# A change to a kernel

A Trainium2 kernel in Tile. Each change is traced through the code before it is run; then its result is given, and at the end why.

## The inputs

From the reference program:

~~~python
D_MODEL = 1024
BATCH = 1
SEQ = 1024
DEPTH = 2
GRID_W = 64
CTX_LEN = 256
HEAD_DIM = 64
CONV_W = 256
CONV_GROUPS = 4
CONV_K = 3
RET_HEADS = 6
RET_W = RET_HEADS * HEAD_DIM
NA_HEADS = 6
NA_W = NA_HEADS * HEAD_DIM
MIX_W = CONV_W + RET_W + NA_W
RET_CHUNK = 128
WIN_H = 8
WIN_W = 16
ROPE_BASE = 10000.0
LN_EPS = 1e-5
DEEPNORM_ALPHA = (2 * DEPTH) ** 0.25
DEEPNORM_BETA = (8 * DEPTH) ** -0.25
PROJ_SPLITS = (RET_W, RET_W, NA_W, NA_W,
               RET_W, RET_W, NA_W, NA_W,
               CONV_W, CONV_W, CONV_W, CONV_W)
PROJ_W = sum(PROJ_SPLITS)
KV_W = 2 * RET_W + 2 * NA_W
kernel_name = 'hybrid_conv_retention_natten_dit'
F32 = jnp.float32
_drawn_inputs = setup_inputs
def setup_inputs(seed: int = 0) -> dict:
    key = jax.random.key(seed)
    ks = jax.random.split(key, 14)
    nrm = jax.random.normal
    x = nrm(ks[0], (BATCH, SEQ, D_MODEL), F32)
    c = nrm(ks[1], (BATCH, D_MODEL), F32)
    ctx = nrm(ks[2], (BATCH, CTX_LEN, D_MODEL), F32)
    c_ctx = nrm(ks[3], (D_MODEL,), F32)
    w_mod = nrm(ks[4], (DEPTH, D_MODEL, 3 * D_MODEL), F32) * (0.5 * D_MODEL ** -0.5)
    b_mod = 0.01 * nrm(ks[5], (DEPTH, 3 * D_MODEL), F32)
    w_in = nrm(ks[6], (DEPTH, D_MODEL, PROJ_W), F32) * (D_MODEL ** -0.5)
    conv_w = nrm(ks[7], (DEPTH, CONV_K, CONV_W), F32) * (CONV_K ** -0.5)
    conv_b = 0.01 * nrm(ks[8], (DEPTH, CONV_W), F32)
    gamma = 1.0 - 2.0 ** (-5.0 - np.arange(RET_HEADS))
    decay_init = np.log(gamma / (1.0 - gamma)).astype(np.float32)
    ret_decay = jnp.asarray(decay_init)[None, None, :] + 0.1 * nrm(ks[9], (DEPTH, 2, RET_HEADS), F32)
    na_rpb = 0.05 * nrm(ks[10], (DEPTH, NA_HEADS, 2 * WIN_H - 1, 2 * WIN_W - 1), F32)
    w_out = nrm(ks[11], (DEPTH, MIX_W, D_MODEL), F32) * (DEEPNORM_BETA * MIX_W ** -0.5)
    ln_g = 1.0 + 0.01 * nrm(ks[12], (DEPTH, D_MODEL), F32)
    ln_b = 0.01 * nrm(ks[13], (DEPTH, D_MODEL), F32)
    return {'x': x, 'c': c, 'ctx': ctx, 'c_ctx': c_ctx, 'w_mod': w_mod, 'b_mod': b_mod,
            'w_in': w_in, 'conv_w': conv_w, 'conv_b': conv_b, 'ret_decay': ret_decay,
            'na_rpb': na_rpb, 'w_out': w_out, 'ln_g': ln_g, 'ln_b': ln_b}
def setup_inputs(seed=0):
    import zlib
    import numpy as np
    out = dict(_drawn_inputs(seed))
    spreads = {}
    factors = {'ctx': 4.059,
     'c_ctx': 3.09,
     'b_mod': 8.0,
     'conv_b': 59.599,
     'na_rpb': 200.0,
     'ln_g': 4.059,
     'ln_b': 3.871}
    for name, (base, spread) in spreads.items():
        noise = np.random.default_rng([zlib.crc32(name.encode()), seed]).standard_normal(out[name].shape)
        drawn = base * np.exp(spread * noise) if base else spread * noise
        out[name] = __import__('jax').numpy.asarray(drawn.astype(out[name].dtype))
    for name, factor in factors.items():
        out[name] = (out[name] * factor).astype(out[name].dtype)
    return out
~~~

## The kernel

This version passes the check below. Parts that the changes do not touch are left out, as marked.

~~~python
import math
from contextlib import ExitStack
import numpy as np
import concourse.bass as bass
import concourse.tile as tile
from concourse import mybir
from concourse._compat import with_exitstack
F = mybir.dt.float32
R = mybir.dt.float32r
AF = mybir.ActivationFunctionType
ALU = mybir.AluOpType
AX = mybir.AxisListType
PSUM = bass.MemoryType.PSUM
DRAM = bass.MemoryType.DRAM
DM, SEQ, CTX, DEPTH = 1024, 1024, 256, 2
TOK = SEQ + CTX
KC = DM // 128
HD = 64
ALPHA = (2 * DEPTH) ** 0.25
EPS = 1e-5
GRP = ((0, 512), (512, 512), (1024, 256))
C_RK, C_RV, C_NK, C_NV, C_RQ, C_RG, C_NQ, C_NG = [384 * i for i in range(8)]
C_CH, C_CB, C_CG, C_CZ = [3072 + 256 * i for i in range(4)]
Y_CONV, Y_RET, Y_NA = (0, 6), (1, 2, 3), (4, 5, 7)
W_OUT_ROWS = (0, 2, 3, 4, 5, 6, 1, 7)
NEG, LOW = -1.0e30, -3.0e38
RPB_W, RPB_LEN, RPB_RUN = 32, 992, 504
LAG = 2
def f32(ap):
    return ap.bitcast(F)
class Order:
    def __init__(self):
        self.t = 0.0
        self.side = []
        self.inside = False
    def start(self, gen):
        job = [gen, self.t]
        self.side.append(job)
        return job
    def step(self, job):
        self.inside = True
        try:
            wait = next(job[0])
            job[1] = self.t + wait
        except StopIteration:
            self.side.remove(job)
        self.inside = False
    def poll(self):
        if self.inside:
            return
        while True:
            due = [j for j in self.side if j[1] <= self.t]
            if not due:
                return
            self.step(due[0])
    def until(self, cond):
        while not cond():
            self.t = max(self.t, min(j[1] for j in self.side))
            self.poll()
    def finish(self, job):
        self.until(lambda: job not in self.side)
@with_exitstack
def backbone(ctx: ExitStack, tc: tile.TileContext, io):
    nc = tc.nc
    pe, act, dve, pool, sp = nc.tensor, nc.scalar, nc.vector, nc.gpsimd, nc.sync
    od = Order()
    def mm(out, lhsT, rhs, start, stop, cost):
        pe.matmul(out, lhsT, rhs, start=start, stop=stop)
        od.t += cost
        od.poll()
    const = ctx.enter_context(tc.tile_pool(name="const", bufs=1))
    wring = ctx.enter_context(tc.tile_pool(name="wring", bufs=5))
    hpool = ctx.enter_context(tc.tile_pool(name="hpool", bufs=1))
    psum = ctx.enter_context(tc.tile_pool(name="psum", bufs=1, space=PSUM))
    dram = ctx.enter_context(tc.tile_pool(name="dram", bufs=1, space=DRAM))
    def bank(tag, bufs):
        return psum.tile([128, 512], F, tag=tag, bufs=bufs, name=f"ps_{tag}")
# ... lines 78 to 81 left out
    def load_const(name, shape):
        t = const.tile(shape, F, name=f"c_{name}")
        sp.dma_start(t, io[name])
        return t
    cT = load_const("cT", [128, KC, 2])
    ident = None
    ones = const.tile([128, 128], F, name="c_ones")
    dve.memset(ones, 1.0)
    mhalf = const.tile([128, 8], F, name="mhalf")
    pool.memset(mhalf, -0.5)
    zero = const.tile([128, 1], F, name="zero")
    pool.memset(zero, 0.0)
    th = const.tile([128, KC, 2], F, name="c_th")
    act.activation(th, cT, AF.Tanh, scale=0.5)
    cs = const.tile([128, KC, 32], F, name="c_silu")
    dve.memset(cs, 0.0)
    c2 = const.tile([128, KC, 2], F, name="c_2silu")
    dve.scalar_tensor_tensor(c2, th, 1.0, cT, ALU.add, ALU.mult)
    dve.tensor_scalar(cs[:, :, 0:2], c2, 0.5, None, ALU.mult)
    def transpose(out, in_):
        pe.transpose(out, in_, ident[:in_.shape[0], :in_.shape[0]])
        od.t += 109
        od.poll()
    class Mod:
        def __init__(self, l):
            self.l = l
            self.bT = const.tile([128, 24], F, tag="bT", bufs=2, name="bT")
            sp.dma_start(self.bT, io["b_modT"][l])
            self.tab = const.tile([128, 24, 2], F, tag="mods", bufs=2, name="mods")
        def load(self, alloc, c0, w):
            out = []
            for hf in range(2):
                t = alloc()
                sp.dma_start(t, io["w_mod"][self.l, hf * 512:(hf + 1) * 512, c0:c0 + w]
                             .rearrange("(k p) c -> p k c", p=128))
                out.append(t)
            return out
        def product(self, dst, tiles, w, hf):
            for j in range(4):
                mm(dst[32 * j:32 * j + 32, :w], cs[:, 4 * hf + j, :], tiles[hf][:, j, :],
                   hf == 0, hf == 1, 80 * w // 128)
        def columns(self, ps, bank, parts):
            n = sum(k for _, k, _ in parts)
            m2 = const.tile([128, 512], F, tag="m2", name="m2")
# ... lines 126 to 130 left out
            for o, k, blk in parts:
                t = const.tile([128, 4, 2], F, tag="msum", bufs=2, name="msum")
# ... lines 133 to 136 left out
        def add_bias(self, t, k, blk):
            dve.scalar_tensor_tensor(
                self.tab[:, blk:blk + k, :], t, 1.0 if 8 <= blk < 16 else 0.0,
                self.bT[:, blk:blk + k].unsqueeze(2).to_broadcast([128, k, 2]),
                ALU.add, ALU.add)
        def background(self, blocks, tmp):
            def load(blk, kk):
                t = tmp.tile([128, 256], F, tag="wm", bufs=4, name="wm")
                sp.dma_start(t, io["w_mod"][self.l, kk * 128:(kk + 1) * 128,
                                            blk * 128:blk * 128 + 256])
                return t
# ... lines 148 to 150 left out
            for i, (blk, kk) in enumerate(todo):
# ... lines 152 to 154 left out
                if kk == 0:
                    acc = const.tile([128, 2, 256], F, tag="m2", name="acc")
# ... lines 157 to 163 left out
                if kk == KC - 1:
# ... lines 165 to 170 left out
                    m = const.tile([128, 2, 2], F, tag="msum", bufs=2, name="msum")
# ... lines 172 to 175 left out
    def split_lo(lo, raw, hi):
        flip[0] += 1
        eng = pool if flip[0] % 4 == 0 else dve
        eng.tensor_tensor(lo, raw, f32(hi), ALU.subtract)
    def wraw():
        return wring.tile([128, 512], F, tag="wr", bufs=3, name="wr")
    def split(raw, nm):
        hi = wring.tile([128, 512], R, tag="wh", name=nm + "h")
        lo = wring.tile([128, 512], R, tag="wl", name=nm + "l")
        act.copy(hi, raw)
        split_lo(lo, raw, hi)
        return hi, lo
    def w_cols(l, c0):
        t = [w_half(l, c0, hf) for hf in range(2)]
        return lambda kk, i: t[kk // 4][i][:, (kk % 4) * 128:(kk % 4 + 1) * 128]
    def w_half(l, c0, hf):
        raw = wraw()
        sp.dma_start(raw.rearrange("p (k c) -> p k c", c=128),
                     io["w_in"][l, hf * 512:(hf + 1) * 512, c0:c0 + 128]
                     .rearrange("(k p) c -> p k c", p=128))
        return split(raw, "w")
    def w_pair(l, ca, cb):
        t = []
        for q in range(4):
            raw = wraw()
            rr = raw.rearrange("p (k c) -> p k c", c=256)
            for j, c0 in enumerate((ca, cb)):
                sp.dma_start(rr[:, :, j * 128:(j + 1) * 128],
                             io["w_in"][l, q * 256:(q + 1) * 256, c0:c0 + 128]
                             .rearrange("(k p) c -> p k c", p=128))
            t.append(split(raw, "w"))
        return lambda kk, i: t[kk // 2][i][:, (kk % 2) * 256:(kk % 2 + 1) * 256]
    def new_h():
        return [[hpool.tile([128, KC, n], R, tag=f"h{j}{g}", name=f"h{j}{g}")
                 for j in range(2)] + [[]] for g, (o, n) in enumerate(GRP)]
    def ready(h, g):
        while h[g][2]:
            od.finish(h[g][2].pop())
    PASS = ((0, 0), (0, 1), (1, 0))
    def accumulate(ps, w, h, g, kks):
        n = GRP[g][1]
        ready(h, g)
        for kk in kks:
            for i, (a, b) in enumerate(PASS):
                mm(ps[:, :n], w(kk, a), h[g][b][:, kk, :], kk == 0 and i == 0,
                   kk == KC - 1 and i == 2, n / 2.37)
    def proj_T(l, c0, evac, h, groups):
        proj_Ts(l, ((c0, evac),), h, groups)
    def proj_Ts(l, units, h, groups):
        units = [(w_cols(l, c0), evac) for c0, evac in units]
        for g in groups:
            for w, evac in units:
                ps = pj()
                accumulate(ps, w, h, g, range(KC))
                evac(g, ps[:, :GRP[g][1]], GRP[g][1])
    def h_tile(h, mods, t, xz, tmp):
# ... lines 232 to 235 left out
        for hf in range(2):
# ... lines 237 to 247 left out
            act.copy(hi, ht)
            pool.tensor_tensor(lo, ht, f32(hi), ALU.subtract)
            yield 1000
    def decay_tables(l, tmp):
        x = tmp.tile([128, 12], F, tag="dk", bufs=8, name="dk")
        sp.dma_start(x, io["decay"][l:l + 1, :].to_broadcast([128, 12]))
        pos1 = tmp.tile([128, 128], F, tag="pos1", bufs=1, name="pos1")
        pos2 = tmp.tile([128, 128], F, tag="pos2", bufs=1, name="pos2")
        posq = tmp.tile([128, 128], F, tag="posq", bufs=1, name="posq")
        posk = tmp.tile([128, 2], F, tag="posk", bufs=1, name="posk")
        for t, nm in ((pos1, "pos1"), (pos2, "pos2"), (posq, "posq"), (posk, "posk")):
            sp.dma_start(t, io[nm])
        def new():
            return tmp.tile([128, 12], F, tag="dk", bufs=8, name="dk")
# ... lines 262 to 274 left out
        lg = const.tile([128, 12], F, tag="lg", name="lg")
        dve.scalar_tensor_tensor(lg, d, -2.0, ab, ALU.mult, ALU.add)
        lgs = const.tile([128, 6], F, tag="lgs", name="lgs")
        dve.tensor_copy(lgs[0:64], lg[0:64, 0:6])
        dve.tensor_copy(lgs[64:128], lg[64:128, 6:12])
        gc = const.tile([128, 2, 3], F, tag="gc", name="gc")
        lgh = lg.rearrange("p (f q h) -> p f q h", f=2, h=2)
        for hh in range(2):
            r = slice(64 * hh, 64 * hh + 64)
            act.activation(gc[r], lgh[r, :, :, hh], AF.Exp, scale=128.0)
        wka = tmp.tile([128, 6, 2], F, tag="wka", bufs=1, name="wka")
# ... lines 286 to 288 left out
        wk = const.tile([128, 6, 2], F, tag="wk", name="wk")
        act.activation(wk, wka, AF.Exp)
        D = tmp.tile([128, 6, 128], F, tag="D", bufs=1, name="D")
        Wq = tmp.tile([128, 6, 128], F, tag="Wq", bufs=1, name="Wq")
        for hh in range(6):
            tm = tmp.tile([128, 128], F, tag="dtmp", bufs=1, name="dtmp")
# ... lines 295 to 299 left out
    def gate_evac(t2, o_ap, y_block, yT, eng=None):
        def f(g, ps, n):
            o = GRP[g][0]
            t = t2("tanh")
            act.activation(t[:, :n], ps, AF.Tanh, scale=0.5)
            dve.scalar_tensor_tensor(t[:, :n], t[:, :n], 1.0, ps, ALU.add, ALU.mult)
            y = t2("ystage")
            (eng or pool).tensor_tensor(y[:, :n], t[:, :n], o_ap(g), ALU.mult)
            sp.dma_start(yT[y_block * 128:(y_block + 1) * 128, o:o + n], y[:, :n])
        return f
    def rope_evac(t2, rc, rs, dst, scale):
        def f(g, ps, n):
            o = GRP[g][0]
            if g == 2:
                act.activation(dst[:, o:o + n], ps, AF.Copy, scale=scale)
                return
            raw, sw = t2("rraw"), t2("rsw")
            act.activation(raw, ps, AF.Copy, scale=scale)
            dve.stream_shuffle(sw, raw, [(i + 16) % 32 for i in range(32)])
            pool.tensor_tensor(raw, raw, rc[:, o:o + n], ALU.mult)
            dve.tensor_tensor(sw, sw, rs[:, o:o + n], ALU.mult)
            dve.tensor_tensor(dst[:, o:o + n], raw, sw, ALU.add)
        return f
    def retention(l, h, yT, vn, ctx_q, begin):
        groups = (0, 1, 2)
        qgroups = groups if ctx_q else (0, 1)
        with ExitStack() as st:
            rp = st.enter_context(tc.tile_pool(name=f"ret{l}", bufs=2, reuse_waits="tile"))
            def t2(nm):
                return rp.tile([128, 512], F, tag="t2", bufs=7, name=nm)
            def proj_V(p, V):
                w = w_pair(l, C_RV + 128 * p, C_NV + 128 * p)
                for t in range(10):
# ... lines 333 to 336 left out
                    for kk in range(KC):
                        for i, (a, b) in enumerate(PASS):
                            mm(ps[:, :256], h[g][a][:, kk, off:off + 128], w(kk, b),
                               kk == 0 and i == 0, kk == KC - 1 and i == 2, 109)
                    sm = rp.tile([128, 2], F, tag="sm", bufs=4, name="sm")
# ... lines 342 to 348 left out
                    nv = rp.tile([128, 128], F, tag="nv", bufs=3, name="nv")
# ... lines 350 to 352 left out
                    else:
                        dst = vn[p][2 * t:2 * t + 1, :]
                        sp.dma_start(bass.AP(tensor=dst.tensor, offset=dst.offset,
                                             ap=[[128, 2], [16 * 128, 64], [1, 128]]), nv)
            def core(p, kT, qT, V, oT):
                ST = rp.tile([128, 10, 2, HD], F, tag="ST", bufs=1, name="ST")
                SS = rp.tile([128, 10, 128], F, tag="SS", bufs=1, name="SS")
                u = [ps_s(), ps_s(), ps_v()]
                def U(c):
                    return u[c // 4][:, c % 4 * 128:c % 4 * 128 + 128]
                def k_transposes(c0, nch):
# ... lines 364 to 368 left out
                    for j in range(nch):
                        c = c0 + j
                        kfb = rp.tile([128, 2, 2, HD], F, tag="kfb", bufs=5, name="kfb")
# ... lines 372 to 379 left out
                def updates(ks):
                    for c, kfb in ks:
                        for hh in range(2):
                            mm(U(c)[hh * 64:hh * 64 + 64], V[:, c, hh * HD:(hh + 1) * HD],
                               kfb[:, hh].rearrange("p f d -> p (f d)"), True, True, 141)
                def chains():
                    seqs = ([8, 9, 0, 1, 2, 3, 4, 5, 6, 7], [9, 8, 7, 6, 5, 4, 3, 2, 1, 0])
                    for fb in range(2):
                        dve.memset(ST[:, seqs[fb][0], fb], 0.0)
                    for i in range(9):
                        for fb in range(2):
                            a, b = seqs[fb][i:i + 2]
                            dve.scalar_tensor_tensor(
                                ST[:, b, fb], ST[:, a, fb], dec["gc"][:, fb, p:p + 1],
                                U(a)[:, fb * HD:(fb + 1) * HD], ALU.mult, ALU.add)
                def states(c0, n):
                    pt = ps_t()
                    for j in range(n):
                        transpose(pt[:, j * 128:(j + 1) * 128],
                                  ST[:, c0 + j].rearrange("p f d -> p (f d)"))
                    act.copy(SS[:, c0:c0 + n], pt[:, :n * 128].rearrange(
                        "p (c d) -> p c d", d=128))
# ... lines 402 to 410 left out
                def scores(g):
                    o, n = GRP[g]
                    nch = n // 128
                    qd = t2("qd")
                    dve.tensor_copy(qd[64:128, :n], qT[0:64, o:o + n])
                    dve.tensor_copy(qd[0:64, :n], qT[64:128, o:o + n])
                    res = []
                    banks = [ps_s(), ps_s()]
                    for j in range(nch):
                        cc = o + j * 128
                        for hh in range(2):
                            r0 = 64 * hh
                            mm(banks[hh][:, j * 128:(j + 1) * 128], kT[r0:r0 + 64, cc:cc + 128],
                               qT[r0:r0 + 64, cc:cc + 128], True, True, 218)
                    for hh in range(2):
                        sps = banks[hh]
                        s_sb = t2("ret_s")
                        dve.tensor_tensor(
                            s_sb[:, :n].rearrange("p (c i) -> p c i", i=128),
                            sps[:, :n].rearrange("p (c i) -> p c i", i=128),
                            dec["D"][:, 2 * p + hh, :].unsqueeze(1)
                            .to_broadcast([128, nch, 128]), ALU.mult)
                        qs = t2("ret_q")
                        for lo in (0, 64):
                            same = (lo == 0) == (hh == 0)
                            src = qT[lo:lo + 64, o:o + n] if same else qd[lo:lo + 64, :n]
                            (pool if lo else dve).tensor_tensor(
                                qs[lo:lo + 64, :n].rearrange("p (c i) -> p c i", i=128),
                                src.rearrange("p (c i) -> p c i", i=128),
                                dec["Wq"][lo:lo + 64, 2 * p + hh, :].unsqueeze(1)
                                .to_broadcast([64, nch, 128]), ALU.mult)
                        res.append((s_sb, qs))
                    return res
                def output(g, sq_in):
                    o, n = GRP[g]
                    ov = ps_v()
                    for j in range(n // 128):
                        c = o // 128 + j
                        for step in range(2):
                            for hh in range(2):
                                dst = ov[hh * 64:hh * 64 + 64, j * 128:(j + 1) * 128]
                                if step == 0:
                                    mm(dst, V[:, c, hh * HD:(hh + 1) * HD],
                                       sq_in[hh][0][:, j * 128:(j + 1) * 128], True, False, 141)
                                else:
                                    mm(dst, SS[:, c, hh * HD:(hh + 1) * HD],
                                       sq_in[hh][1][:, j * 128:(j + 1) * 128], False, True, 141)
                    act.copy(oT[:, o:o + n], ov[:, :n])
                    sq = t2("ret_sq")
                    act.activation(sq[:, :n], oT[:, o:o + n], AF.Square)
                    return sq
                def norm(g, sq):
                    o, n = GRP[g]
                    nch = n // 128
                    vps = ps_t()
                    np_ = 32 * nch
                    for j in range(nch):
                        mm(vps[32 * j:32 * j + 32, :128], selv, sq[:, j * 128:(j + 1) * 128],
                           True, True, 80)
                    ct = rp.tile([128, 128], F, tag="ct", bufs=1, name="ct")
                    dve.transpose(ct[:np_], vps[:np_, :128])
                    c8 = rp.tile([128, 4, 2], F, tag="c8", bufs=2, name="c8")
                    pool.tensor_scalar(
                        c8[:np_], ct[:np_].rearrange("p (b c) -> p b c", c=32)[:, :, 0:2],
                        1.0 / HD, EPS, ALU.mult, ALU.add)
                    r8 = rp.tile([128, 4, 2], F, tag="r8", bufs=2, name="r8")
                    pool.tensor_tensor(r8[:np_], c8[:np_], mhalf[:np_, 0:8].rearrange(
                        "p (b c) -> p b c", c=2), ALU.pow)
                    rr = rp.tile([128, 4, 2, 2], F, tag="rr", bufs=2, name="rr")
                    rh = rp.tile([128, 4, 2], R, tag="rh", bufs=2, name="rh")
                    dve.tensor_copy(rh[:np_], r8[:np_])
                    dve.tensor_copy(rr[:np_, :, 0, :], f32(rh[:np_]))
                    dve.tensor_tensor(rr[:np_, :, 1, :], r8[:np_], f32(rh[:np_]), ALU.subtract)
                    yield 6500
                    rt = ps_t()
                    transpose(rt[0:16, :np_], rr[:np_].rearrange("p b x h -> p (b x h)"))
                    r16 = rp.tile([16, 4, 128], R, tag="r16", bufs=1, name="r16")
                    dve.tensor_tensor(r16[:, :, :np_],
                                      rt[0:16, :np_].unsqueeze(1).to_broadcast([16, 4, np_]),
                                      mask16.unsqueeze(2).to_broadcast([16, 4, np_]), ALU.mult)
                    yield 2700
                    bc = ps_t()
                    mm(bc[:, :n].rearrange("p (b q) -> p b q", b=4), sel16,
                       r16[:, :, :np_], True, True, n / 2.37)
                    ov_v = oT[:, o:o + n].rearrange("p (g b t) -> p b g t", b=4, t=32)
                    dve.tensor_tensor(ov_v, ov_v,
# ... lines 497 to 500 left out
                for c0 in ((8,) if ctx_q else ()) + (0, 4):
                    states(c0, 2 if c0 == 8 else 4)
                    yield 1000
                for i, g in enumerate(order):
                    sq = output(g, sc)
                    yield 800
# ... lines 507 to 512 left out
            for p in range(3):
                tiles.append(dict(
                    kT=rp.tile([128, TOK], F, tag="kT", name="kT"),
                    qT=rp.tile([128, TOK], F, tag="qT", name="qT"),
                    V=rp.tile([128, 10, 128], F, tag="V", name="V"),
                    oT=rp.tile([128, TOK], F, tag="oT", bufs=3, name="oT")))
            rc = rp.tile([128, SEQ], F, tag="rc", bufs=1, name="rc")
            rs = rp.tile([128, SEQ], F, tag="rs", bufs=1, name="rs")
# ... lines 521 to 523 left out
            for p in range(3):
                T = tiles[p]
                k_ev = rope_evac(t2, rc, rs, T["kT"], HD ** -0.5)
                q_ev = rope_evac(t2, rc, rs, T["qT"], 1.0)
                if p == 0:
                    begin(k_ev, q_ev)
                    dec = decay_tables(l, rp)
                    proj_V(p, T["V"])
                else:
                    proj_T(l, C_RK + 128 * p, k_ev, h, groups)
                    proj_T(l, C_RQ + 128 * p, q_ev, h, qgroups)
                    proj_V(p, T["V"])
                if job is not None:
                    od.finish(job)
                job = od.start(core(p, T["kT"], T["qT"], T["V"], T["oT"]))
            for p in range(3):
                def normed(g):
                    od.until(lambda: (p, g) in done)
                    return tiles[p]["oT"][:, GRP[g][0]:GRP[g][0] + GRP[g][1]]
                proj_T(l, C_RG + 128 * p, gate_evac(t2, normed, Y_RET[p], yT),
                       h, (2, 0, 1) if ctx_q else (0, 1))
    def natten_conv(l, h, yT, vn, ctx_q, aside, w_out):
        qgroups = (2, 0, 1) if ctx_q else (0, 1)
        groups = (0, 1, 2) if ctx_q else (0, 1)
        segs = ((0, SEQ), (SEQ, TOK)) if ctx_q else ((0, SEQ),)
        with ExitStack() as st:
            gp = st.enter_context(tc.tile_pool(name=f"gate{l}", bufs=1, side="right",
                                               reuse_waits="tile"))
            np_cm = tc.tile_pool(name=f"na{l}", bufs=2, reuse_waits="tile")
            np_ = np_cm.__enter__()
            def flipped(t, o, rows):
                return bass.AP(tensor=t.tensor, offset=t[:, o:o + 1].offset,
                               ap=[list(t.ap[0]), [-8, rows], [8 * rows, 4], [-1, 8]])
            def t2(nm, dt=F):
                return gp.tile([128, 512], dt, tag="t2", bufs=4, name=nm)
            def k_evac(KS):
                def f(g, ps, n):
                    o = GRP[g][0]
                    for hh in range(2):
                        a, b = 64 * hh, 64 - 64 * hh
                        if g < 2:
                            src = ps.rearrange("p (r c) -> p c r", c=64)
                            hi, lo = (KS[x:x + 64, hh, 0:SEQ].rearrange(
                                "p (c r) -> p c r", r=16)[:, :, 8 * g:8 * g + 8] for x in (a, b))
                        else:
                            src = ps
                            hi, lo = (KS[x:x + 64, hh, o:o + n] for x in (a, b))
                        act.copy(hi, src[a:a + 64])
                        dve.tensor_tensor(lo, src[a:a + 64], f32(hi), ALU.subtract)
                return f
            def q_evac(QH, QL):
                def f(g, ps, n):
                    o = GRP[g][0]
                    qs = t2("qs")
                    if g < 2:
                        for x in range(2):
                            act.activation(flipped(qs, 256 * x + 63, 8),
                                           ps.rearrange("p (r x b c) -> p x r b c", x=2, b=4,
                                                        c=8)[:, x], AF.Copy, scale=HD ** -0.5)
                        src = qs.rearrange("p (k i) -> p k i", i=64)
                        sel = lambda t: t[:, 0:SEQ].rearrange(
                            "p (k i) -> p k i", i=128)[:, :, 64 - 64 * g:128 - 64 * g]
                    else:
                        act.activation(qs[:, :n], ps, AF.Copy, scale=HD ** -0.5)
                        src = qs[:, :n]
                        sel = lambda t: t[:, o:o + n]
                    for hh in range(2):
                        a, b = 64 * hh, 64 - 64 * hh
                        dve.tensor_copy(sel(QH[a:a + 64, hh]), src[a:a + 64])
                        act.copy(sel(QH[b:b + 64, hh]), src[a:a + 64])
                        dve.tensor_tensor(sel(QL[a:a + 64]), src[a:a + 64],
                                          f32(sel(QH[a:a + 64, hh])), ALU.subtract)
                return f
            def scores(dst, QH, QL, KS, hh, qo, ko, n):
                a = 64 * hh
                mm(dst, QH[:, hh, qo:qo + 128], KS[:, hh, ko:ko + n], True, False, n / 2.35)
                mm(dst, QL[a:a + 64, qo:qo + 128], KS[a:a + 64, hh, ko:ko + n], False, True,
                   n / 2.35)
            def col(nm):
                return np_.tile([128, 1], F, tag=nm, bufs=3, name=nm)
            def normalize(P, n, s):
                r = col("rc1")
                dve.reciprocal(r, s)
                dve.tensor_scalar(P[:, :n], P[:, :n], r, 0.5, ALU.mult, ALU.mult)
            def window(k):
                return max(k - 1, 0), 3 if 0 < k < 7 else 2
            def core(p, QH, QL, KS, oN):
                VA = np_.tile([128, 10, 128], F, tag="VA", bufs=1, name="VA")
                sp.dma_start(VA, vn[p].rearrange("(a p) d -> p a d", p=128))
                bias = []
                for hh in range(2):
                    E = t2("E")
                    rp = io["rpb"][l, 2 * p + hh]
                    sp.dma_start(E[:, :RPB_RUN], bass.AP(
                        tensor=rp.tensor, offset=rp.offset,
                        ap=[[RPB_W, 16], [1, 8], [1, RPB_RUN]]))
                    tabs = []
                    for o, nc_ in ((8, 16), (0, 24), (0, 16)):
                        B = np_.tile([128, nc_, 16], F, tag=f"B{len(tabs)}", name="B")
                        pool.tensor_tensor(
                            B, bass.AP(tensor=E.tensor, offset=E[:, o:o + 1].offset,
                                       ap=[list(E.ap[0]), [1, nc_], [RPB_W, 16]]),
                            rmask.unsqueeze(1).to_broadcast([128, nc_, 16]), ALU.add)
                        if nc_ == 24:
                            pool.tensor_tensor(B, B, cmask.unsqueeze(2)
                                               .to_broadcast([128, 24, 16]), ALU.add)
                        tabs.append(B.rearrange("p c r -> p (c r)"))
                    bias.append(tabs)
                def s_ctx(i):
                    t, hh = i // 2, i % 2
                    sc = ps_s()
                    scores(sc[:, :256], QH, QL, KS, hh, SEQ + t * 128, SEQ, 256)
                    nm = col("nm")
                    dve.tensor_reduce(nm, sc[:, :256], AX.X, ALU.max)
                    dve.tensor_scalar(nm, nm, -1.0, None, ALU.mult)
                    P = np_.tile([128, 640], F, tag="P", bufs=LAG + 2, name="P")
                    s1 = col("sa")
                    act.activation(P[:, :256], sc[:, :256], AF.Exp, bias=nm, accum_out=s1)
                    normalize(P, 256, s1)
                    return P
                def s_lat(i):
                    k, hh = i // 2, i % 2
                    k0, nt = window(k)
                    n = 128 * nt
                    B = bias[hh][(k > 0) + (k == 7)]
                    sc, sl = ps_s(), ps_s()
                    scores(sc[:, :256], QH, QL, KS, hh, k * 128, SEQ, 256)
                    scores(sl[:, :n], QH, QL, KS, hh, k * 128, k0 * 128, n)
                    m0, mx, nm = col("m0"), col("mx"), col("nm")
                    P = np_.tile([128, 640], F, tag="P", bufs=LAG + 2, name="P")
                    dve.tensor_tensor_reduce(
                        P[:, :256], sc[:, :256], zero.to_broadcast([128, 256]), 1.0, LOW,
                        ALU.add, ALU.max, m0)
                    dve.tensor_tensor_reduce(
                        P[:, 256:256 + n], sl[:, :n], B, 1.0, m0, ALU.add, ALU.max, mx)
                    dve.tensor_scalar(nm, mx, -1.0, None, ALU.mult)
                    s = col("sa")
                    act.activation(P[:, :256 + n], P[:, :256 + n], AF.Exp, bias=nm, accum_out=s)
                    normalize(P, 256 + n, s)
                    return P
                def turn(P, nt):
                    PT = np_.tile([128, 640], F, tag="PT", bufs=4, name="PT")
                    pt = ps_t()
                    for i in range(min(nt, 4)):
                        transpose(pt[:, i * 128:(i + 1) * 128], P[:, i * 128:(i + 1) * 128])
                    n = min(nt, 4) * 128
                    act.copy(PT[:, :n], pt[:, :n])
                    if nt > 4:
                        pt = ps_t()
                        transpose(pt[:, :128], P[:, 512:640])
                        dve.tensor_copy(PT[:, 512:640], pt[:, :128])
                    return PT
                def pv(ov, vals, PTs):
                    for i, v in enumerate(vals):
                        for hh in range(2):
                            mm(ov[hh * 64:hh * 64 + 64], v[:, hh * HD:(hh + 1) * HD],
                               PTs[hh][:, i * 128:(i + 1) * 128], i == 0, i == len(vals) - 1, 141)
                items = ([("c", i) for i in range(4)] if ctx_q else []) + \
                    [("l", i) for i in range(16)]
                Ps, PTs, ov = {}, {}, None
                yield 3000
                n = len(items)
                for step in range(n + LAG + 3):
                    if step < n:
                        kind, i = items[step]
                        Ps[kind, i] = s_lat(i) if kind == "l" else s_ctx(i)
                        if step == n - 1:
                            passed.add(("scores", p))
                    back = step - LAG - 2
                    if 0 <= back < n and items[back][1] % 2 == 1:
                        kind, i = items[back]
                        k = i // 2
                        pair = [PTs.pop((kind, i - 1)), PTs.pop((kind, i))]
                        vals = [VA[:, a, :] for a in (8, 9)]
                        if kind == "l":
                            k0, nt = window(k)
                            vals += [VA[:, a, :] for a in range(k0, k0 + nt)]
                        c = k % 4
                        if c == 0:
                            ov = ps_v()
                        pv(ov[:, c * 128:(c + 1) * 128], vals, pair)
                        if kind == "c" and k == 1:
                            act.copy(oN[:, SEQ:TOK], ov[:, :256])
                        elif kind == "l" and c == 3:
                            act.copy(oN[:, 0:SEQ].rearrange(
                                "p (r x b c) -> p x r b c", x=2, b=4, c=8)[:, k // 4],
                                flipped(ov, 127, 16))
                    back = step - LAG
                    if 0 <= back < n:
                        kind, i = items[back]
                        PTs[kind, i] = turn(Ps.pop((kind, i)), 2 + window(i // 2)[1] if kind == "l" else 2)
                    yield (1800 if p < 2 else 1500) if step < n else 800
            cw = const.tile([128, 2, 3], F, tag="cw", name="cw")
            cbias = const.tile([128, 2], F, tag="cbias", name="cbias")
            sp.dma_start(cw, io["conv_w"][l])
            sp.dma_start(cbias, io["conv_b"][l])
            def conv(b):
                u = gp.tile([128, TOK], F, tag="u", name="u")
                t = gp.tile([128, TOK], F, tag="cv", name="cv")
                def ev_cg(g, ps, n):
                    act.copy(u[:, GRP[g][0]:GRP[g][0] + n], ps)
                def ev_ch(g, ps, n):
                    v = u[:, GRP[g][0]:GRP[g][0] + n]
                    dve.tensor_tensor(v, v, ps, ALU.mult)
                def ev_cb(g, ps, n):
                    v = t[:, GRP[g][0]:GRP[g][0] + n]
                    dve.scalar_tensor_tensor(v, ps, 0.5, v, ALU.mult, ALU.mult)
                proj_T(l, C_CG + 128 * b, ev_cg, h, groups)
                yield
                proj_T(l, C_CH + 128 * b, ev_ch, h, groups)
                for a, e in segs:
                    dve.tensor_scalar(t[:, a:e], u[:, a:e], cw[:, b, 1:2], cbias[:, b:b + 1],
                                      ALU.mult, ALU.add)
                    dve.scalar_tensor_tensor(t[:, a + 1:e], u[:, a:e - 1], cw[:, b, 0:1],
                                             t[:, a + 1:e], ALU.mult, ALU.add)
                    dve.scalar_tensor_tensor(t[:, a:e - 1], u[:, a + 1:e], cw[:, b, 2:3],
                                             t[:, a:e - 1], ALU.mult, ALU.add)
                yield
                proj_T(l, C_CB + 128 * b, ev_cb, h, groups)
                yield
                z = (C_CZ + 128 * b, gate_evac(
                    t2, lambda g: t[:, GRP[g][0]:GRP[g][0] + GRP[g][1]], Y_CONV[b], yT,
                    dve if b else None))
                if b == 0:
                    proj_T(l, *z, h, groups)
                else:
                    proj_Ts(l, (gate(2), z), h, groups)
                yield
            def conv_units():
                for b in range(2):
                    yield from conv(b)
            cu = conv_units()
            KSs = [np_.tile([128, 2, TOK], R, tag="KS", name="KS") for _ in range(3)]
            state = {}
            def keys(p):
                proj_T(l, C_NK + 128 * p, k_evac(KSs[p]), h, (0, 1, 2))
            def queries(p):
                QH = np_.tile([128, 2, TOK], R, tag="QH", bufs=1, name="QH")
                QL = np_.tile([128, TOK], R, tag="QL", bufs=1, name="QL")
                proj_T(l, C_NQ + 128 * p, q_evac(QH, QL), h, qgroups)
                return QH, QL
            def begin(p, Q):
                oN = gp.tile([128, TOK], F, tag="oN", name="oN")
                state[p] = oN
                def run():
                    yield from core(p, *Q, KSs[p], oN)
                    passed.add(("out", p))
                    if p == 2:
                        np_cm.__exit__(None, None, None)
                        while side in od.side:
                            yield 500
                        yield from w_out()
                return od.start(run())
            def gate(p):
                def values(g):
                    od.until(lambda: ("out", p) in passed)
                    return state[p][:, GRP[g][0]:GRP[g][0] + GRP[g][1]]
                return C_NG + 128 * p, gate_evac(t2, values, Y_NA[p], yT, dve if p == 2 else None)
            passed = set()
            side = od.start(aside(gp))
            keys(0)
            job = begin(0, queries(0))
            for p in (1, 2):
                next(cu)
                next(cu)
                keys(p)
                od.until(lambda: ("scores", p - 1) in passed)
                Q = queries(p)
                proj_T(l, *gate(p - 1), h, groups)
                job = begin(p, Q)
            next(cu)
            next(cu)
            next(cu)
            next(cu)
            od.finish(job)
    mod = Mod(0)
    h = new_h()
    x1 = dram.tile([SEQ, DM], F, name="x1")
    spool_cm = tc.tile_pool(name="start", bufs=1, reuse_waits="tile")
    spool = spool_cm.__enter__()
    xs = [spool.tile([128, n // 128, DM], F, name=f"x{g}") for g, (o, n) in enumerate(GRP)]
    STAGES = ((0,), (1, 2), (3, 4), (5, 6), (7,))
    def stage_load(kks):
        w = 128 * len(kks)
        al = lambda: spool.tile([128, 4, 256], F, tag="wm0", bufs=8, name="wm0")[:, :, :w]
        tiles = [mod.load(al, c0 + 128 * kks[0], w) for c0 in (0, 1024)]
        return tiles
    def stage_x(kks):
        cols = slice(kks[0] * 128, kks[-1] * 128 + 128)
        for g, (o, n) in enumerate(GRP):
            src = (io["ctx"] if g == 2 else io["x"][o:o + n])[:, cols]
            sp.dma_start(xs[g][:, :, cols], src.rearrange("(j p) c -> p j c", p=128))
    have = set()
    def stage(kks, tiles):
        nk = len(kks)
        yield 0 if kks[0] == 0 else 2500
        ps = ps_v()
        for i in range(2):
            for hf in range(2):
                mod.product(ps[:, 128 * nk * i:128 * nk * (i + 1)], tiles[i], 128 * nk, hf)
        yield from mod.columns(ps[:, :256 * nk], ps_v,
                               ((0, nk, kks[0]), (nk, nk, 8 + kks[0])))
        for g, (o, n) in enumerate(GRP):
            v = 1 if g == 2 else 0
            for kk in kks:
                pt = ps_t()
                for j in range(n // 128):
                    transpose(pt[:, j * 128:(j + 1) * 128],
                              xs[g][:, j, kk * 128:(kk + 1) * 128])
                ht = spool.tile([128, 512], F, tag="ht", bufs=3, name="ht")
                dve.tensor_scalar(ht[:, :n], pt[:, :n], mod.tab[:, 8 + kk, v:v + 1],
                                  mod.tab[:, kk, v:v + 1], ALU.mult, ALU.add)
                act.copy(h[g][0][:, kk, :], ht[:, :n])
                (pool if kk % 2 else dve).tensor_tensor(
                    h[g][1][:, kk, :], ht[:, :n], f32(h[g][0][:, kk, :]), ALU.subtract)
                have.add((g, kk))
# ... lines 840 to 843 left out
    def first_w(u):
        return lambda kk, i: wts[u][kk // 4][i][:, (kk % 4) * 128:(kk % 4 + 1) * 128]
    def small():
        nonlocal ident
        ident = load_const("ident", [128, 128])
    def begin_stage(i):
        kks = STAGES[i]
        tiles = stage_load(kks)
        if i == 0:
            small()
        stage_x(kks)
        if 0 in kks or 4 in kks:
            for u, c0 in enumerate((C_RK, C_RQ)):
                wts[u].append(w_half(0, c0, kks[-1] // 4))
        return od.start(stage(kks, tiles))
    begin_stage(0)
    for i, kks in enumerate(STAGES):
        if i + 1 < len(STAGES):
            begin_stage(i + 1)
        if i == 1:
# ... lines 864 to 866 left out
            sel16 = const.tile([16, 128], R, name="sel16r")
# ... lines 868 to 876 left out
    def first(k_ev, q_ev):
        for g, (o, n) in enumerate(GRP):
            k_ev(g, acc_k[g][:, :n], n)
            if g < 2:
                q_ev(g, acc_q[g][:, :n], n)
        ps = pj()
        accumulate(ps, first_w(1), h, 2, range(KC))
        q_ev(2, ps[:, :CTX], CTX)
    def early(l, h):
        wk, wq = w_cols(l, C_RK), w_cols(l, C_RQ)
        todo = [(wk, 0, pj()), (wq, 0, pj()), (wk, 1, pj()), (wq, 1, ps_s())]
        for w, g, ps in todo:
            accumulate(ps, w, h, g, range(KC))
        def begin(k_ev, q_ev):
            for (w, g, ps), ev in zip(todo, (k_ev, q_ev) * 2):
                ev(g, ps[:, :512], 512)
            ps = pj()
            accumulate(ps, wk, h, 2, range(KC))
            k_ev(2, ps[:, :CTX], CTX)
        return begin
    for l in range(DEPTH):
        last = l == DEPTH - 1
        yT = dram.tile([DM, TOK], F, name=f"yT{l}")
        vn = [dram.tile([TOK, 128], F, name=f"vn{l}{p}") for p in range(3)]
        mod_l = mod
        mod_n = None if last else Mod(l + 1)
        def aside(tmp):
            yield from mod_l.background(range(16, 24, 2), tmp)
            if mod_n is not None:
                yield from mod_n.background(range(0, 16, 2), tmp)
        retention(l, h, yT, vn, not last, first)
        with ExitStack() as st:
            wo, held, op, job = [], [], None, None
            def gate_rows(v, held):
                for hf in range(2):
                    ps = ps_s()
                    dg = const.tile([128, 512], F, tag="m2", name="dg")
                    dve.tensor_tensor(
                        dg.rearrange("p (j c) -> p j c", c=128),
                        ident.unsqueeze(1).to_broadcast([128, 4, 128]),
                        mod_l.tab[:, 16 + 4 * hf:20 + 4 * hf, v:v + 1]
                        .to_broadcast([128, 4, 128]), ALU.mult)
                    yield 3000
                    mm(ps, ones, dg, True, True, 866)
                    held.append(ps)
            def gate_copy(held):
                gt = op.tile([128, DM], F, tag="gt", name="gt")
                for hf, ps in enumerate(held):
                    act.copy(gt[:, hf * 512:(hf + 1) * 512], ps)
                return gt
            def w_out():
                nonlocal op, job
                op = st.enter_context(tc.tile_pool(name=f"wo{l}", bufs=1, reuse_waits="tile"))
                wo.extend([op.tile([128, KC, 512], R, name=f"wo{i}{j}") for j in range(2)]
# ... lines 931 to 942 left out
            lp = st.enter_context(tc.tile_pool(name=f"ln{l}", bufs=2, side="right",
                                               reuse_waits="tile"))
            lng = lp.tile([128, DM], F, bufs=1, name="lng")
            lnb = lp.tile([128, DM], F, bufs=1, name="lnb")
            sp.dma_start(lng, io["ln_g"][l:l + 1, :].to_broadcast([128, DM]))
            sp.dma_start(lnb, io["ln_b"][l:l + 1, :].to_broadcast([128, DM]))
            def lt2(nm):
                return lp.tile([128, 512], F, tag="t2", name=nm)
            def load_y(t):
                ys = []
                for hf in range(2):
                    raw = wraw()
                    sp.dma_start(raw.rearrange("p (k t) -> p k t", t=128),
                                 yT[hf * 512:(hf + 1) * 512, t * 128:(t + 1) * 128]
                                 .rearrange("(k p) t -> p k t", p=128))
                    ys.append(split(raw, "y"))
                return ys
# ... lines 960 to 962 left out
            for t in range(8 if last else 10):
# ... lines 964 to 970 left out
                z = lp.tile([128, DM], F, tag="z", name="z")
                if l == 0:
                    src = (io["x"][t * 128:(t + 1) * 128] if t < 8
                           else io["ctx"][(t - 8) * 128:(t - 7) * 128])
                else:
                    src = x1[t * 128:(t + 1) * 128, :]
                sp.dma_start(z, src)
                w = 256 if last and t == 7 else 512
                stats = lp.tile([128, DM // w, 6], F, tag=f"st{w}", name="st")
                for c in range(DM // w):
                    hf, o = c * w // 512, c * w % 512
                    ps = pj()
                    for kk in range(KC):
                        yy = ys[kk // 4]
                        for i, (a, b) in enumerate(PASS):
                            mm(ps[:, :w], yy[a][:, (kk % 4) * 128:(kk % 4 + 1) * 128],
                               wo[hf][b][:, kk, o:o + w], kk == 0 and i == 0,
                               kk == KC - 1 and i == 2, w / 2.37)
# ... lines 989 to 993 left out
                mv = lp.tile([128, 2], F, tag="mv", name="mv")
                dve.bn_aggr(mv, stats)
                rstd = lp.tile([128, 1], F, tag="rstd", name="rstd")
                pool.tensor_scalar(rstd, mv[:, 1:2], EPS, 1.0, ALU.add, ALU.mult)
                pool.tensor_tensor(rstd, rstd, mhalf[:, 0:1], ALU.pow)
                for c in range(0, DM, 512):
                    cols = slice(c, c + 512)
# ... lines 1001 to 1018 left out
def _constants():
# ... lines 1020 to 1046 left out
    sign = np.tile(np.concatenate([-np.ones(nf, f), np.ones(nf, f)]), 2)
# ... lines 1048 to 1059 left out
def kernel(**inputs):
# ... lines 1061 to 1083 left out
    arrays = {k: np.ascontiguousarray(v) for k, v in arrays.items()}
    nc = _bacc.Bacc("TRN2", target_bir_lowering=False, num_devices=1)
    io = {
        k: nc.dram_tensor(f"in_{k}", v.shape, _mybir.dt.from_np(v.dtype),
# ... lines 1088 to 1090 left out
    io["out"] = nc.dram_tensor("out_0", (SEQ, DM), _mybir.dt.float32,
# ... lines 1092 to 1097 left out
~~~

## The check

Each version is built for the chip and then run in the instruction-level simulator with its race detector on. The run must end, and the outputs must be finite and agree with the reference within bounds. A version can fail by a data race, a semaphore race, a deadlock, NaN or inf, wrong values, a read of memory that it has not written, or a refusal by the build. The simulator fills memory that was never written with NaN and refuses most reads of bytes that still belong to an earlier tile. Tile gives a tile its slot at its first write; tiles of one tag take their slots in the order in which the code first writes them, while other ready work may be reordered; a deadlock over slots is found when the kernel is built.

## Change 1, to the kernel above

~~~diff
--- before.py
+++ after.py
@@ -591,14 +591,12 @@
                         a, b = 64 * hh, 64 - 64 * hh
                         dve.tensor_copy(sel(QH[a:a + 64, hh]), src[a:a + 64])
                         act.copy(sel(QH[b:b + 64, hh]), src[a:a + 64])
-                        dve.tensor_tensor(sel(QL[a:a + 64]), src[a:a + 64],
+                        dve.tensor_tensor(sel(QL[a:a + 64, hh]), src[a:a + 64],
                                           f32(sel(QH[a:a + 64, hh])), ALU.subtract)
                 return f
             def scores(dst, QH, QL, KS, hh, qo, ko, n):
-                a = 64 * hh
-                mm(dst, QH[:, hh, qo:qo + 128], KS[:, hh, ko:ko + n], True, False, n / 2.35)
-                mm(dst, QL[a:a + 64, qo:qo + 128], KS[a:a + 64, hh, ko:ko + n], False, True,
-                   n / 2.35)
+                for i, Q in enumerate((QH, QL)):
+                    mm(dst, Q[:, hh, qo:qo + 128], KS[:, hh, ko:ko + n], i == 0, i == 1, n / 2.2)
             def col(nm):
                 return np_.tile([128, 1], F, tag=nm, bufs=3, name=nm)
             def normalize(P, n, s):
@@ -636,7 +634,7 @@
                     nm = col("nm")
                     dve.tensor_reduce(nm, sc[:, :256], AX.X, ALU.max)
                     dve.tensor_scalar(nm, nm, -1.0, None, ALU.mult)
-                    P = np_.tile([128, 640], F, tag="P", bufs=LAG + 2, name="P")
+                    P = np_.tile([128, 640], F, tag="P", bufs=LAG + 1, name="P")
                     s1 = col("sa")
                     act.activation(P[:, :256], sc[:, :256], AF.Exp, bias=nm, accum_out=s1)
                     normalize(P, 256, s1)
@@ -650,7 +648,7 @@
                     scores(sc[:, :256], QH, QL, KS, hh, k * 128, SEQ, 256)
                     scores(sl[:, :n], QH, QL, KS, hh, k * 128, k0 * 128, n)
                     m0, mx, nm = col("m0"), col("mx"), col("nm")
-                    P = np_.tile([128, 640], F, tag="P", bufs=LAG + 2, name="P")
+                    P = np_.tile([128, 640], F, tag="P", bufs=LAG + 1, name="P")
                     dve.tensor_tensor_reduce(
                         P[:, :256], sc[:, :256], zero.to_broadcast([128, 256]), 1.0, LOW,
                         ALU.add, ALU.max, m0)
@@ -662,7 +660,7 @@
                     normalize(P, 256 + n, s)
                     return P
                 def turn(P, nt):
-                    PT = np_.tile([128, 640], F, tag="PT", bufs=4, name="PT")
+                    PT = np_.tile([128, 640], F, tag="PT", bufs=3, name="PT")
                     pt = ps_t()
                     for i in range(min(nt, 4)):
                         transpose(pt[:, i * 128:(i + 1) * 128], P[:, i * 128:(i + 1) * 128])
@@ -753,13 +751,15 @@
                 for b in range(2):
                     yield from conv(b)
             cu = conv_units()
+            QL = np_.tile([128, 2, TOK], R, tag="QL", bufs=1, name="QL")
+            for hh in range(2):
+                pool.memset(f32(QL[64 - 64 * hh:128 - 64 * hh, hh]), 0.0)
             KSs = [np_.tile([128, 2, TOK], R, tag="KS", name="KS") for _ in range(3)]
             state = {}
             def keys(p):
                 proj_T(l, C_NK + 128 * p, k_evac(KSs[p]), h, (0, 1, 2))
             def queries(p):
                 QH = np_.tile([128, 2, TOK], R, tag="QH", bufs=1, name="QH")
-                QL = np_.tile([128, TOK], R, tag="QL", bufs=1, name="QL")
                 proj_T(l, C_NQ + 128 * p, q_evac(QH, QL), h, qgroups)
                 return QH, QL
             def begin(p, Q):
~~~

### Trace

1. Hunks in order.
- q_evac: the low-part write goes to `sel(QL[a:a + 64, hh])`; QL gains a head dimension.
- scores: the second matmul, formerly on 64 rows of QL and KS, becomes one over 128 rows, `Q[:, hh, qo:qo + 128]` against `KS[:, hh, ko:ko + n]`. The cost becomes n/2.2 each.
- s_ctx and s_lat: tag "P" goes from bufs 4 to 3 (LAG + 1, LAG = 2).
- turn: tag "PT" goes from 4 to 3.
- Before KSs: QL is allocated once as [128, 2, TOK] R, with two Pool memsets of the opposite halves.
- queries: the local QL is removed.

2. Shapes in q_evac. `QL[a:a + 64, hh]` is [64, 1280], the shape of `QH[a:a + 64, hh]`, which passes through the same `sel`. For g < 2, `t[:, 0:SEQ].rearrange("p (k i) -> p k i", i=128)[:, :, 64 - 64 * g:128 - 64 * g]` gives [64, 8, 64]. src[a:a+64] is `p (k i)` with i=64, also [64, 8, 64]. For g = 2, both are [64, 256]. The three operands agree, and all start at partition a, so the two SBUF inputs share a quadrant.

3. Are all bytes of QL written before the second matmul reads 128 rows? For hh = 0: a = 0, q_evac writes rows 0..63 of QL[:, 0], and the memset covers `QL[64 - 0:128 - 0, 0]`, rows 64..127. For hh = 1: q_evac writes rows 64..127 of QL[:, 1], and the memset covers rows 0..63. Columns: the memset spans all 1280. q_evac writes 0..511 and 512..1023 through g = 0, 1 as offsets 64..127 and 0..63 of each 128 block, so 0..1023 is full. Columns 1024..1279 come from g = 2, present only with ctx_q. Without ctx_q, `items` has only "l" entries and qo = k*128 ends at 1023. Nothing unwritten is read.

4. KS rows: k_evac writes hi to rows a.. and lo to rows b.. for each hh, for groups (0, 1, 2), as `keys` always asks. KS[:, hh] is full over 1280 columns. The 128-row read of the low pass meets finite values everywhere.

5. Values. First matmul: QH rows a hold hi(q), rows b hold a copy of hi(q) from `act.copy(sel(QH[b:b + 64, hh]), ...)`. With KS it gives hi(q)hi(k) + hi(q)lo(k). Second: rows a give lo(q)hi(k), rows b give 0·lo(k) = 0. The old second matmul gave lo(q)hi(k) from rows a only. The sum is the same. start is `i == 0`, stop is `i == 1`, as True/False and False/True before. In s_lat, sc and sl are separate banks and each group is closed before the next opens.

6. Do the zeros survive p = 1 and p = 2? The tile is not re-requested, and q_evac writes only rows a of head hh. No other line writes QL, so the zero halves persist. The start of a new layer calls natten_conv again, which makes a new QL and memsets it again.

7. Name resolution. `queries` reads QL from natten_conv's scope and returns (QH, QL). `core(p, QH, QL, KS, oN)` and `q_evac(QH, QL)` have it as a parameter. The definition stands before the first call `begin(0, queries(0))`. Inside scores, `for i, Q` is local to that function, so core's `i` is untouched.

8. Overwrite while still read: queries(1) writes QL after `od.until(lambda: ("scores", p - 1) in passed)`. That flag is set after the last s_lat call has been emitted, so all reads of the old lo(q) precede the writes in program order. Tile then tracks write-after-read on the same tile and adds the semaphore. Previously a slot release did this. No unordered pair arises, and no new tile waits on a reader that is issued later.

9. P with 3 slots. Step 0 writes P0, step 1 P1, step 2 P2 and then, later in the same step, turn(P0). Step 3 writes P3, which takes P0's slot; P0's last reads, the transposes, were emitted in step 2. Middle, step 10: P10 is requested with P8 and P9 live; P7 was turned in step 9. With ctx_q, n = 20: step 19 writes the last, and steps 20 and 21 turn items 18 and 19. Three live at most.

10. PT with 3 slots. Item j is turned in step j + 2. The pair (i−1, i), i odd, is consumed in step i + 4, before that step's turn. Steps 2, 3, 4 create PT0, PT1, PT2. Step 5: back = 1, the pv on (0, 1) comes first, then turn(3) takes PT0's slot. Step 6 turns item 4 into PT1's slot. Step 7: pv on (2, 3), then turn(5) into PT2's slot. The live set is at most {i−1, i, i+1}. The last pair (18, 19) is consumed at step 23, and the range goes to 20 + 2 + 3 = 25. For n = 16 the last pair goes at step 19 of 0..20. Could the first step be worse, with item parity broken between "c" and "l"? There are 4 "c" items, an even number, so the parity of position and i agree. No slot cycle.

11. A correction to step 10: the pair of index 1 is reached at step = 1 + LAG + 2 = 5, agreeing with i + 4 only for i = 1. For "l" items the position, not i, is what counts; the count stands when i is read as position.

12. Space in np_. QL: 1280·4 = 5120 bytes becomes 10240, +5120. P: one slot fewer, −2560. PT: −2560. The net is zero bytes per partition. QL is now placed before the KS tiles and lives through the pool, but it had bufs=1 in the same pool before.

13. The new Pool memsets. Destination is SBUF, 64 partitions starting at 64 and 0, fp32 view; GpSimd may write SBUF. They go into space that the retention pool used before; `reuse_waits="tile"` and Tile's tracking order that. The matmul on TensorE reading rows written by Pool gets its semaphore from Tile, since the `f32` bitcast still names the same tile. One question stays: might the build require a rounded float32r producer for a float32r matmul operand? No printed line has an fp32 memset feeding one. Zero is exact in either form, and the Trainium skill does not say that such a check exists. This stays a residual risk without a supporting line.

14. Matmul legality: K = 128, M = 128, N up to 384, 1536 bytes, under one 2 KiB bank. Both operands are float32r and start at partition 0, as in the first matmul of the old code.

15. Cost change: `n / 2.2` moves `od.t` and hence where side jobs are interleaved. In core, each ps_s bank is used within one step, since no yield stands between s_lat's scores and its reads; `self.inside` blocks polling there. pv's `ov` spans yields, as before; main-line projections use pj. background and the w_out body are partly left out, so their bank use is not weighed.

16. Weighing: no printed line fails. The riskiest new access is the 128-row read of QL, closed by `pool.memset(f32(QL[64 - 64 * hh:128 - 64 * hh, hh]), 0.0)` and by q_evac's never writing those rows. The reduced P and PT counts are exactly enough, and the space sum is unchanged. The forecast is a pass, with the float32r producer question as the main doubt.

Verdict before the run: it passes the check (chance of passing: 88 in 100).

### Result

The version passed the check. It also gave the right result on a Trainium2 chip.

## Why change 1 passed

A near version was refused by the build:

~~~text
ValueError: Not enough space for pool "na0" with 72.46875 kb per partition, max_allocated=0 in MemoryType.SB. There was 68.40625 kb per partition left
  Pool allocated at kernel.py:553
  line 1094, in kernel: backbone(tc, io)
~~~

From that version to this one:

~~~diff
--- before.py
+++ after.py
@@ -635,5 +635,5 @@
                     dve.tensor_reduce(nm, sc[:, :256], AX.X, ALU.max)
                     dve.tensor_scalar(nm, nm, -1.0, None, ALU.mult)
-                    P = np_.tile([128, 640], F, tag="P", bufs=LAG + 2, name="P")
+                    P = np_.tile([128, 640], F, tag="P", bufs=LAG + 1, name="P")
                     s1 = col("sa")
                     act.activation(P[:, :256], sc[:, :256], AF.Exp, bias=nm, accum_out=s1)
@@ -649,5 +649,5 @@
                     scores(sl[:, :n], QH, QL, KS, hh, k * 128, k0 * 128, n)
                     m0, mx, nm = col("m0"), col("mx"), col("nm")
-                    P = np_.tile([128, 640], F, tag="P", bufs=LAG + 2, name="P")
+                    P = np_.tile([128, 640], F, tag="P", bufs=LAG + 1, name="P")
                     dve.tensor_tensor_reduce(
                         P[:, :256], sc[:, :256], zero.to_broadcast([128, 256]), 1.0, LOW,
@@ -661,5 +661,5 @@
                     return P
                 def turn(P, nt):
-                    PT = np_.tile([128, 640], F, tag="PT", bufs=4, name="PT")
+                    PT = np_.tile([128, 640], F, tag="PT", bufs=3, name="PT")
                     pt = ps_t()
                     for i in range(min(nt, 4)):
~~~

The tight place that this change touches is the SBUF space of pool `na0`. QL grows from `[128, TOK]` to `[128, 2, TOK]`, from 5120 to 10240 bytes per partition. The near version had this growth with `bufs=LAG + 2` for P and `bufs=4` for PT. It asked for 72.46875 kb where 68.40625 kb were left, 4.0625 kb too much. One slot of `[128, 640]` in F is 2560 bytes. Dropping one P and one PT slot frees 5120 bytes, giving 67.46875 kb, 0.9375 kb inside. The size rule comes from the message, the sum from the code.

The smaller rings must still carry the software pipeline. P is turned two steps after it is written, so the fourth P comes one step after the first one's last read. For PT, `pv` stands before `turn` in a step: at step 5 the pair (0, 1) is consumed before item 3 needs the first slot. Three slots suffice in both.

The 128-row low product keeps its value because `pool.memset(f32(QL[64 - 64 * hh:128 - 64 * hh, hh]), 0.0)` zeroes the half beside each head's low part. q_evac writes only `QL[a:a + 64, hh]`, and QL is taken once per call of `natten_conv`, so the zeros serve all three pairs.

The trace in hindsight. The forecast was right. Step 12 decided the space question: +5120 − 2560 − 2560 is zero. It relied on the passing pool fitting and formed no total; the message now gives the margin. Steps 9 and 10 showed that three slots suffice, and steps 3 to 6 closed the zero halves.

Step 11 is false in "agreeing with i + 4 only for i = 1": the step is i + LAG + 2 = i + 4 for every odd position. Context item 3 is consumed at step 7, and without ctx_q position and index agree throughout.

Steps 5 and 15 rested on ps_s, whose definition is left out, and step 13 guessed that retention's former space lies under QL. The result settles step 13's doubt: the build accepts the fp32 view memset for a float32r operand, and the chip run was right too.

To carry over. When an operand is widened with zero padding in a nearly full pool, add up the pool's bytes per partition, trace each shortened ring through the order of take and last read within a step, and check that no later write touches the zero half.
